# A change to a kernel

A Trainium2 kernel in raw Bass. Each change is traced through the code before it is run; then its result is given, and at the end why.

## The inputs

From the reference program:

~~~python
D_MODEL = 1024
BATCH = 1
SEQ = 1024
DEPTH = 1
HEAD_DIM = 64
MIX_WIDTH = D_MODEL
RWKV_WIDTH = 3 * D_MODEL // 8
LRU_WIDTH = D_MODEL // 4
SBA_WIDTH = MIX_WIDTH - RWKV_WIDTH - LRU_WIDTH
RWKV_HEADS = RWKV_WIDTH // HEAD_DIM
LRU_BLOCKS = LRU_WIDTH // HEAD_DIM
SBA_HEADS = SBA_WIDTH // HEAD_DIM
DECAY_RANK = 64
ICLR_RANK = 64
GATE_RANK = 128
RWKV_GN_EPS = 64e-5
CONV_WIDTH = 4
LRU_C = 8.0
SBA_BLOCK = 128
RWKV_COLS = 3 * RWKV_WIDTH + DECAY_RANK + ICLR_RANK + GATE_RANK
LRU_COLS = 2 * LRU_WIDTH
SBA_COLS = 3 * SBA_WIDTH
IN_COLS = RWKV_COLS + LRU_COLS + SBA_COLS
N_EXPERTS = 16
N_GROUPS = 4
EXPERTS_PER_GROUP = N_EXPERTS // N_GROUPS
TOP_K = 2
D_EXPERT = 512
MOE_BLOCK = 256
ALPHA = (2.0 * DEPTH) ** 0.25
BETA = (8.0 * DEPTH) ** -0.25
LN_EPS = 1e-5
RMS_EPS = 1e-6
kernel_name = 'hymba_rwkv7_rglru_stickbreak_grouped_moe'
~~~

The reference program's inputs, by name, type and shape:

~~~text
x: float32 [1, 1024, 1024]
w_in: float32 [1, 1024, 3072]
shift_mu: float32 [1, 1408]
rwkv_w0: float32 [1, 384]
rwkv_w_up: float32 [1, 64, 384]
rwkv_a0: float32 [1, 384]
rwkv_a_up: float32 [1, 64, 384]
rwkv_g_up: float32 [1, 128, 384]
rwkv_k_k: float32 [1, 384]
rwkv_k_a: float32 [1, 384]
rwkv_r_k: float32 [1, 384]
rwkv_ln_g: float32 [1, 384]
rwkv_ln_b: float32 [1, 384]
lru_conv_w: float32 [1, 4, 256]
lru_conv_b: float32 [1, 256]
lru_wa: float32 [1, 4, 64, 64]
lru_ba: float32 [1, 256]
lru_wx: float32 [1, 4, 64, 64]
lru_bx: float32 [1, 256]
lru_lambda: float32 [1, 256]
lru_norm_g: float32 [1, 256]
sba_norm_g: float32 [1, 384]
w_out: float32 [1, 1024, 1024]
ln1_g: float32 [1, 1024]
ln1_b: float32 [1, 1024]
ln2_g: float32 [1, 1024]
ln2_b: float32 [1, 1024]
router_w: float32 [1024, 16]
router_b: float32 [16]
exp_w_gate: float32 [1, 16, 1024, 512]
exp_w_up: float32 [1, 16, 1024, 512]
exp_w_down: float32 [1, 16, 512, 1024]
~~~

## The kernel

This version passes the check below. Parts that the changes do not touch are left out, as marked.

~~~python
import math
from contextlib import ExitStack
import concourse.bass as bass
from concourse import mybir
F32 = mybir.dt.float32
BF16 = mybir.dt.bfloat16
I32 = mybir.dt.int32
U32 = mybir.dt.uint32
U8 = mybir.dt.uint8
ALU = mybir.AluOpType
ACT = mybir.ActivationFunctionType
AX = mybir.AxisListType
D = 1024
S = 1024
P = 128
NT = S // P
KT = D // P
RW_W, LRU_W, SBA_W = 384, 256, 384
HD = 64
C = 64
NPAIR = RW_W // P
RW_T, LRU_T, SBA_T = 11, 4, 6
# ... lines 23 to 26 left out
HB = 512
E_N, E_G, G_E, E_F = 16, 4, 4, 512
# ... lines 29 to 33 left out
ROWS = S + P
NPE = E_N // 2
MAXR = 2 * S // C + NPE
def wait(e, sem, v):
    if v > 0:
        e.wait_ge(sem, v)
def layer_kernel(nc, t, out):
    ctx = ExitStack()
    with ctx:
        def sb(name, shape, dt=F32):
            return ctx.enter_context(nc.sbuf_tensor(name, shape, dt))
        def sem(name):
            return ctx.enter_context(nc.semaphore(name))
        ident = sb("ident", [P, P])
# ... lines 48 to 54 left out
        restart = sb("restart", [P, S], BF16)
# ... lines 56 to 60 left out
        pc = sb("pc", [P, NPAIR, S // C])
        carry = sb("carry", [P, 2])
        RK = sb("RK", [P, RW_T + 6, S])
        RW = RK[:, 0:RW_T, :]
        KB = RK[:, RW_T:RW_T + 6, :]
        YT = sb("YT", [P, KT, S])
        SQ = sb("SQ", [P, 9, S])
        XS = sb("XS", [P, 12, S])
        TT = sb("TT", [P, 3, S])
        SV = SQ[:, 6:9, :].rearrange("p a b -> p (a b)").rearrange("p (n c) -> p n c", c=SBA_W)
# ... lines 71 to 85 left out
        PS = [ctx.enter_context(nc.psum_tensor(f"PS{i}", [P, 2 * HB], F32)) for i in range(4)]
# ... lines 87 to 91 left out
        s_x = [sem(f"x_or_sums_loaded{i}") for i in range(NT)]
# ... lines 93 to 119 left out
        s_acc, s_put, s_gc = sem("sums_initialized"), sem("scatter_tokens_picked"), sem("block_gate_picked")
        s_hot, s_idp, s_idx, s_x1d = [sem(x) for x in ("dispatch_one_hots", "tokens_in_psum", "block_tokens", "x1_stored")]
        s_pick = sem("block_tokens_picked")
        s_third = [sem(f"weight_thirds_loaded{k}") for k in range(5)]
        s_xg, s_xgp, s_ta, s_td = sem("block_rows"), sem("block_transposed"), sem("xgT_act"), sem("xgT_dve")
        s_g1, s_u1, s_si, s_hd = sem("gate_in_psum"), sem("up_in_psum"), sem("silu_done"), sem("hidden_done")
        s_htp, s_htd, s_y1 = sem("hidden_transposed"), sem("hiddenT_copied"), sem("down_in_psum")
        s_hd2, s_htp2, s_hta = sem("hidden_done_2"), sem("hidden_transposed_2"), sem("hiddenT_copied_2_act")
        s_ya, s_yd, s_ys = sem("y_act"), sem("y_dve"), sem("y_stored")
        s_tick = [sem("sp_passed_wait"), sem("pool_passed_wait")]
# ... lines 130 to 135 stand in the diff
        s_bd, s_ba, s_bt, s_bo = sem("attn_dve"), sem("attn_act"), sem("attnT_copied"), sem("attn_out_copied")
        s_ns = sem("head_squares_act")
        s_na, s_np, s_nd = sem("head_norm_act"), sem("head_norm_pe"), sem("head_norm_dve")
        s_fm, s_fg, s_fq = [sem(f"rwkv_norm_{x}_in_psum") for x in ("means", "gates", "squares")]
        s_f1d, s_f2d, s_f3d, s_f4d = [sem(f"rwkv_norm_{x}") for x in ("centered", "scaled", "biased", "gated")]
        s_fa, s_fb, s_wo2 = sem("rwkv_norm_squared"), sem("rwkv_norm_root"), sem("w_out_late_loaded")
# ... lines 142 to 145 left out
        def proj_sp(e):
            for ct in range(CT):
                if ct >= 4:
                    wait(e, s_pp, ct - 3)
                e.dma_start(XS[:, 8 + ct % 4, :], t["w_in"][ct]).then_inc(s_w[ct % 4], 16)
                if ct < 2:
                    for kt in range(0, 1) if ct == 0 else range(1, KT):
                        e.dma_start(XS[:, kt, :], t["xT"][kt]).then_inc(s_x[kt], 16)
            for k in range(1, 4):
                wait(e, s_pp, CT - 4 + k)
                e.dma_start(XS[:, 8 + k, :], t["w_v"][:, (k - 1) * S:k * S]).then_inc(s_w[k], 16)
        FIRST_PAIR, PAIRS, WHOLE = 2, 6, 2
        XSUM = [SQ[:, 2 * i:2 * i + 2, :].rearrange("p a b -> p (a b)").rearrange("p (k c) -> p k c", k=4) for i in range(4)]
        XQ = {(j, k): XS[:, 4 * j:4 * j + 4, k * HB:(k + 1) * HB] for j in range(2) for k in range(2)}
        WSUM = YT[:, 0:3, :].rearrange("p a b -> p (a b)").rearrange("p (s i c) -> p s i c", s=2, i=3)
        def weights_of(p):
            n = FIRST_PAIR + 2 * p
            a, b = [XS[:, 8 + (n + i) % 4, :] for i in range(2)]
            s1, s2, s4 = [WSUM[:, p % 2, i, :] for i in range(3)]
            return n, a[:, 0:HB], a[:, HB:S], b[:, 0:HB], b[:, HB:S], s1, s2, s4
        def pair_rows(p):
            n = FIRST_PAIR + 2 * p
            return (YT[:, 3 + n, :], YT[:, 4 + n, :]) if n < LRU_T else (YT[:, 7, :], TT[:, 2, :])
        def x_sums(e):
            for kt in range(KT):
                wait(e, s_x[kt], 16)
            e.tensor_tensor(XSUM[0], XQ[0, 1], XQ[0, 0], ALU.subtract).then_inc(s_ts, 1)
            wait(e, s_ts, 1)
            e.tensor_tensor(XSUM[1], XQ[1, 1], XSUM[0], ALU.subtract).then_inc(s_ts, 1)
            e.tensor_tensor(XSUM[2], XQ[1, 1], XQ[0, 1], ALU.subtract).then_inc(s_ts, 1)
            wait(e, s_ts, 2)
            e.tensor_tensor(XSUM[3], XQ[1, 0], XSUM[1], ALU.subtract).then_inc(s_ts, 1)
        def weight_sums(e, p):
# ... lines 179 to 185 left out
            e.tensor_tensor(s2, s1, a1, ALU.subtract).then_inc(s_ss, 1)
            wait(e, s_ss, 4 * p + 2)
            e.tensor_tensor(b1, a1, b1, ALU.subtract).then_inc(s_ss, 1)
            e.tensor_tensor(s4, a2, s2, ALU.subtract).then_inc(s_ss, 1)
# ... lines 190 to 220 left out
        def pair_act(e, p, after):
# ... lines 222 to 225 left out
            e.copy(A[:, 0:HB], quarter(p, 0)).then_inc(s_me, 1)
            after(n)
            after(n + 1)
            if r >= 0:
                wait(e, s_derived, 1)
                wait(e, s_md, 7 * (p + 1))
                for i, x in enumerate((A, B)):
                    e.activation(RW[:, r + i, :], x, ACT.Identity, scale=v1(V_NMU + r + i)).then_inc(s_pa, 1)
        def pair_dve(e, p, after):
# ... lines 235 to 242 left out
            add(A[:, HB:S], 1, A[:, 0:HB])
# ... lines 244 to 248 left out
            add(B[:, 0:HB], 3, A[:, HB:S])
            wait(e, s_mp, 5 * p + 5)
            wait(e, s_md, d0 + 3)
            add(B[:, HB:S], 4, B[:, 0:HB])
            add(A[:, HB:S], 4, A[:, HB:S])
# ... lines 254 to 258 left out
            add(A[:, HB:S], 6, A[:, HB:S])
            if r >= 0:
                for i, x in enumerate((A, B)):
                    wait(e, s_pa, r + i + 1)
                    e.scalar_tensor_tensor(RW[:, r + i, 1:S], x[:, 0:S - 1], v1(V_MU + r + i), RW[:, r + i, 1:S],
# ... lines 264 to 277 left out
        def first_pe(e):
            for kt in range(KT):
                wait(e, s_x[kt], 16)
                for n in range(2):
                    if kt == 0:
                        wait(e, s_w[n], 16)
                    for half in range(2):
                        m = e.matmul(PS[n][:, half * HB:(half + 1) * HB], XS[:, 8 + n, kt * P:(kt + 1) * P],
                                     XS[:, kt, half * HB:(half + 1) * HB], start=kt == 0, stop=kt == KT - 1)
                    if kt == KT - 1:
                        m.then_inc(s_pp, 1)
        def proj_pe(e, n):
            proj_free(e, n)
            acc = PS[n % 2]
            if n < CT:
                wait(e, s_w[n % 4], 16 * (n // 4 + 1))
                for half in range(2):
                    if half and paired(n - 2):
                        wait(e, s_md, 7 * PAIRS)
                    for kt in range(KT):
                        m = e.matmul(acc[:, half * HB:(half + 1) * HB], XS[:, 8 + n % 4, kt * P:(kt + 1) * P],
                                     XS[:, kt, half * HB:(half + 1) * HB], start=kt == 0, stop=kt == KT - 1)
# ... lines 300 to 309 left out
        def proj_act(e, n):
            wait(e, s_pp, n + 1)
            if n < LRU_T:
                e.copy(YT[:, 3 + n, :], PS[n % 2][:, :]).then_inc(s_pe, 1)
            elif n < RW_END:
                r = n - LRU_T
                wait(e, s_derived, 1)
                e.activation(RW[:, r, :], PS[n % 2][:, :], ACT.Identity, scale=v1(V_NMU + r)).then_inc(s_pa, 1)
            elif n < RW_END + NPAIR:
                e.mul(SQ[:, n - RW_END, :], PS[n % 2][:, :], HD ** -0.5).then_inc(s_pe, 1)
            elif n < CT:
                e.copy(SQ[:, n - RW_END, :], PS[n % 2][:, :]).then_inc(s_pe, 1)
            else:
                e.copy(SV[:, n - CT, :], PS[n % 2][:, 0:SBA_W]).then_inc(s_pe, 1)
# ... lines 324 to 328 left out
        def exp_ln(e):
            e.preload_act_table_set("natural_log_exp_and_others")
# ... lines 331 to 335 left out
            def step(ins):
                ins.then_inc(s_ld[u], 1)
                n[0] += 1
                return n[0]
# ... lines 340 to 379 left out
        def lru_act(e, u, part):
            A, B, Cc, Dd, G, X = lru_bufs(u)
            if part == 0:
# ... lines 383 to 388 left out
                e.activation(B, B, ACT.Tanh, scale=0.7978845608028654).then_inc(s_la, 1)
# ... lines 390 to 398 left out
                e.activation(B, Cc, ACT.Tanh, scale=v1(V_C + u)).then_inc(s_la, 1)
                return
            if part == 2:
                wait(e, s_lp, u * LP + 3)
                wait(e, s_la, u * LA + 10)
                e.activation(B, PS[2][:, :], ACT.Ln, scale=1.0 / HD, bias=consts[:, 0:1]).then_inc(s_la, 1)
                wait(e, s_la, u * LA + 11)
                e.activation(B, B, ACT.Exp, scale=-0.5).then_inc(s_la, 1)
# ... lines 407 to 409 left out
            e.activation(Cc, Cc, ACT.Exp, scale=v1(V_NC + u)).then_inc(s_la, 1)
# ... lines 411 to 414 left out
            e.activation(X, B, ACT.Ln, scale=2.0).then_inc(s_la, 1)
            wait(e, s_ld[u], 10)
            wait(e, s_la, u * LA + 8)
            e.activation(A, A, ACT.Exp, scale=0.5).then_inc(s_la, 1)
# ... lines 419 to 451 left out
        def rw_act(e, g, part):
            T1, T2, T3, K, B, Y, r, k, v = rw_bufs(g)
            a0, d0, p0 = g * RA + 1, g * RD, g * RP
            if part == 0:
# ... lines 456 to 467 left out
                e.activation(Y, k, ACT.Square, scale=v1(V_KK + g)).then_inc(s_ra, 1)
                return
            if part == 2:
                wait(e, s_rd, d0 + 7)
                wait(e, s_ra, a0 + 6)
                e.activation(T3, T2, ACT.Exp, scale=-DECAY).then_inc(s_ra, 1)
                wait(e, s_ra, a0 + 7)
                e.activation(T2, T2, ACT.Exp, scale=DECAY).then_inc(s_ra, 1)
# ... lines 476 to 479 left out
            e.activation(Y, Y, ACT.Ln, scale=2.0 ** 16).then_inc(s_ra, 1)
            wait(e, s_ra, a0 + 4)
            e.activation(Y, Y, ACT.Exp, scale=-0.5, bias=consts[:, 1:2]).then_inc(s_ra, 1)
            wait(e, s_rd, d0 + 3)
            wait(e, s_ra, a0 + 5)
            e.activation(T1, T1, ACT.Exp, scale=-DECAY).then_inc(s_ra, 1)
# ... lines 486 to 489 left out
            def step(ins):
                ins.then_inc(s_rd, 1)
                n[0] += 1
# ... lines 493 to 554 left out
        def masks_pool(e):
# ... lines 556 to 564 left out
            for dst, src in const_loads:
                e.dma_start(dst, src).then_inc(s_const, 16)
# ... lines 567 to 569 left out
            def step(ins):
                ins.then_inc(s_own, 1)
                n[0] += 1
                e.wait_ge(s_own, n[0])
# ... lines 574 to 608 left out
        def lam_act(e):
# ... lines 610 to 613 left out
            e.activation(a, a, ACT.Exp, scale=-1.0).then_inc(s_lamc, 1)
# ... lines 615 to 647 left out
        def mats_pool(e):
# ... lines 649 to 655 left out
            for b in range(NB):
# ... lines 657 to 671 left out
                e.tensor_copy(KS[DIAG[1], 1, :], KB[DIAG[1], 1, tk]).then_inc(s_mo, 1)
# ... lines 673 to 823 left out
        def mats_act(e, b):
            yield
            def rows(g, bank):
                wait(e, s_pk, 3 * b + g + 1)
                e.copy(BUF[:, g, KK:KKC + 1, :], RB(bank).rearrange("p (k c) -> p k c", k=4)).then_inc(s_tok, 1)
            def level(lv):
                wait(e, s_pm, b * NM1 + lv)
                e.copy(blocks(M1), spread(PS[2 + lv % 2])).then_inc(s_m1, 1)
# ... lines 832 to 849 left out
            e.copy(JG[:, :, :], PS[3][:, :].rearrange("p (c x) -> p c x", c=2)[:, :, 0:2 * GC]).then_inc(s_wy, 1)
            yield
            wait(e, s_pj, b + 1)
            e.copy(JG[:, :, :], PS[3][:, :].rearrange("p (c x) -> p c x", c=2)[:, :, 0:2 * GC]).then_inc(s_jg, 1)
# ... lines 854 to 938 left out
        def rnorm_root(e, j):
            g, t, O, Y, x, bank, squares = item(j)
            wait(e, s_fq, j + 1)
            e.activation(x, squares, ACT.Ln, scale=1.0 / HD, bias=consts[:, 2:3]).then_inc(s_fb, 1)
            wait(e, s_fb, 2 * j + 1)
            e.activation(x, x, ACT.Exp, scale=-0.5).then_inc(s_fb, 1)
# ... lines 945 to 967 left out
        two = lambda x: x.rearrange("p (h c) -> p h c", h=2)
# ... lines 969 to 972 left out
        heads = [(hh, slice(hh * HD, (hh + 1) * HD)) for hh in range(2)]
        def sba_pe(e, j):
# ... lines 975 to 980 left out
            if step == 3:
# ... lines 982 to 984 left out
                for hh, h in heads:
                    ins = e.matmul(Z[:, hh, 0:w], SQ[h, g, i * P:(i + 1) * P], SQ[h, 3 + g, lo:hi],
# ... lines 987 to 989 left out
            if step in (0, 2):
# ... lines 991 to 993 left out
                for k in range(len(tiles)):
                    ins = e.transpose(PS[1][:, k * P:(k + 1) * P], E2[u % 2][:, hh, k * P:(k + 1) * P], ident[:, :])
# ... lines 996 to 1010 left out
        def sba_turned(e, u, hh):
            if 0 <= u < NU:
# ... lines 1013 to 1015 left out
                e.copy(AT2[u % 2][:, hh, 0:w], PS[1][:, 0:w]).then_inc(s_bt, 1)
        def sba_act(e, j):
# ... lines 1018 to 1025 left out
            if step == 2 and last:
                wait(e, s_bv, u + 1)
                e.copy(YT[:, 5 + g, i * P:(i + 1) * P], PS[1][:, HB + (i % 4) * P:HB + (i % 4 + 1) * P])\
                 .then_inc(s_bo, 1)
            if step == 3:
# ... lines 1031 to 1034 left out
                e.activation(E2[u % 2][:, :, 0:w], Z[:, :, 0:w], ACT.Sigmoid, scale=-1.0).then_inc(s_ba, 1)
# ... lines 1036 to 1055 left out
        def sba_weights(e, u):
# ... lines 1057 to 1060 left out
            if not last:
                e.tensor_tensor(two(carry[:, :]), R[:, :, 0:1], keep[:, :, 0:1], ALU.mult).then_inc(s_bc, 1)
                wait(e, s_bc, carried[u] + 1)
                if w == P:
                    e.tensor_scalar_max(carry[:, :], carry[:, :], ident[:, 0:1]).then_inc(s_bc, 1)
# ... lines 1066 to 1077 left out
        SN = [(TT[:, 2, :], PS[0]), (TT[:, 1, :], PS[0]), (TT[:, 2, :], PS[1])]
        def snorm_square(e, g):
# ... lines 1080 to 1084 left out
            e.activation(SN[g][0], YT[:, 5 + g, :], ACT.Square).then_inc(s_ns, 1)
        def snorm_root(e, g):
            x, sums = SN[g]
            wait(e, s_np, g + 1)
            e.activation(x, sums[:, :], ACT.Ln, scale=1.0 / HD, bias=consts[:, 0:1]).then_inc(s_na, 1)
            wait(e, s_na, 2 * g + 1)
            e.activation(x, x, ACT.Exp, scale=-0.5).then_inc(s_na, 1)
        def snorm_pe(e, g):
            x, sums = SN[g]
# ... lines 1094 to 1096 left out
            heads_sum(e, sums, x).then_inc(s_np, 1)
        def beside_act(e, k):
            if k == 2:
                exp_ln(e)
# ... lines 1101 to 1118 left out
        def snorm_dve(e, g):
            wait(e, s_na, 2 * g + 2)
            e.scalar_tensor_tensor(YT[:, 5 + g, :], YT[:, 5 + g, :], v1(V_SG + g), SN[g][0], ALU.mult, ALU.mult)\
                .then_inc(s_nd, 1)
        WO = [SQ[:, i, :] for i in (5, 6, 7, 0, 3, 1, 4, 2)]
        XR = [KB[:, i, :] for i in (3, 4, 5, 0, 1, 2)]
        LN1 = [SQ[:, 8, :], TT[:, 2, :]]
        LN2 = [XS[:, 0, :], XS[:, 1, :]]
        X1 = RW[:, 0:NT, :]
        X1T = TT[:, 0, :]
        RX = RW[:, 8:11, :].rearrange("p a b -> p (a b)")
        roff = [0]
        def small(n):
            a = roff[0]
            roff[0] += n
            return RX[:, a:a + n]
        ones, onesb, beforeb = small(P), small(P // 2).bitcast(BF16), small(P // 2).bitcast(BF16)
# ... lines 1136 to 1142 stand in the diff
        NCOL = MAXR + 1
        col_iota, row_iota = small(NCOL).bitcast(I32), small(P).bitcast(I32)
        tile_no, row_one, row_trash = small(2 * NT), small(1), small(1)
        block_tok = small(NCOL).bitcast(U32)
# ... lines 1147 to 1152 stand in the diff
        NORM_D, NORM_A = 6, 3
        def over(x, n):
            return x.rearrange("p (m o) -> p m o", o=1).broadcast_to([P, x.shape[1], n])
        def under(x, n):
            return x.rearrange("p (o m) -> p o m", o=1).broadcast_to([P, n, x.shape[1]])
        def out_residual(e, i):
            d0 = NORM_D * i
            x, st, m = XR[i % 6], stats[:, i % 2, :], mv[:, i, :]
# ... lines 1161 to 1171 left out
        def out_shift(e, i):
            m = mv[:, i, :]
# ... lines 1174 to 1189 left out
        def out_root_act(e, i):
            m, d0, a0 = mv[:, i, :], NORM_D * i, NORM_A * i
# ... lines 1192 to 1194 left out
            e.activation(m[:, 2:3], m[:, 2:3], ACT.Exp, scale=-0.5).then_inc(s_n1a, 1)
        def out_norm_act(e, i):
            m, d0, a0 = mv[:, i, :], NORM_D * i, NORM_A * i
            wait(e, s_n1d, d0 + 4)
            wait(e, s_n1a, a0 + 2)
            e.activation(X1[:, i, :], XR[i % 6], ACT.Identity, scale=m[:, 2:3], bias=m[:, 3:4]).then_inc(s_n1a, 1)
        def store_x1(e, i):
            wait(e, s_n1d, NORM_D * (i + 1))
            e.dma_start(x1d[i * P:(i + 1) * P, :], X1[:, i, :]).then_inc(s_x1d, 16)
            if i == 0:
                e.dma_start(x1d[S:ROWS, :], X1[:, i, :]).then_inc(s_x1d, 16)
        def mixed_sp(e):
            for k, kts in enumerate(((3, 4), (5, 6))):
# ... lines 1208 to 1236 left out
        def out_pe(e, i, halves=range(2), kts=OUT_KT):
            for half in halves:
                for kt in kts:
# ... lines 1240 to 1254 left out
                    ins = e.matmul(PS[i % 2][:, half * HB:(half + 1) * HB], YT[:, kt, i * P:(i + 1) * P],
# ... lines 1256 to 1391 left out
        def logits_act(e, i):
            wait(e, s_x1p, i + 1)
            wait(e, s_lg, i)
            e.copy(X1T, PS[2][:, :]).then_inc(s_x1t, 1)
# ... lines 1396 to 1405 left out
        def router_consts_pe(e):
# ... lines 1407 to 1410 left out
            e.matmul(PS[3][:, HB - 2 * E_N:HB], ones, rt_sums, start=True, stop=True).then_inc(s_csp, 1)
# ... lines 1412 to 1415 left out
        def logits_dve(e, i):
            m, l = mv[:, i, :], lg[:, i * E_N:(i + 1) * E_N]
# ... lines 1418 to 1424 left out
        lg, pr, pm, pos = [small(NT * E_N) for _ in range(4)]
        am = small(NT * E_N // 2).bitcast(BF16)
        hi, lo = [small(2 * NT * E_G) for _ in range(2)]
        cand, rank4, either = [small(NT * G_E) for _ in range(3)]
        oh4, top = small(2 * NT * G_E), small(2 * NT * G_E)
        oh12, k16_2 = small(2 * NT * E_N), small(2 * NT * E_N)
        oh1, oh2, k16 = oh12[:, 0:NT * E_N], oh12[:, NT * E_N:], k16_2[:, 0:NT * E_N]
        q1, q2, q3, g4 = [small(NT * E_G) for _ in range(4)]
        c8 = [small(NT) for _ in range(3)]
        halves, key, in_order, zero, row_at, row_of = [small(E_N) for _ in range(6)]
        rounds, r_end, r_sta = [small(NPE) for _ in range(3)]
        ahead_of, holds, weighed = [YT[:, 1, P * k:P * (k + 1)] for k in range(3)]
        pos_i, pos_h = [YT[:, 1, P * k:P * (k + 1)].bitcast(I32) for k in (3, 4)]
        n_int = small(E_N).bitcast(I32)
        place, place_f, empty = small(2 * NT), small(NCOL), small(NCOL)
        place_i, place_b, place_r = [small(2 * NT).bitcast(I32) for _ in range(3)]
        row_hot = YT[:, 3, :].bitcast(BF16)
        col_hot = YT[:, 4, 0:2 * NT * NCOL].bitcast(BF16).rearrange("p (k v c) -> p k v c", v=2, c=NCOL)
        in_col = YT[:, 4, 2 * NT * NCOL:3 * NT * NCOL].bitcast(BF16).rearrange("p (k c) -> p k c", c=NCOL)
        gate_hot = YT[:, 2, 0:3 * NT * NCOL].bitcast(BF16).rearrange("p (k v c) -> p k v c", v=3, c=NCOL)
        gate_bf = YT[:, 2, 3 * NT * NCOL:3 * NT * NCOL + 3 * NT].bitcast(BF16).rearrange("p (v k) -> p v k", v=3)
        assert roff[0] <= 3 * S
        def te(x):
            return x.rearrange("p (i e) -> p i e", e=E_N)
        def router_pool(e):
            wait(e, s_f4d, len(ITEMS))
            e.memset(ones, 1.0)
# ... lines 1452 to 1459 left out
            e.iota(half_row, [[C, 2], [0, NPE]], base=0, channel_multiplier=0, allow_small_or_imprecise_dtypes=True)
            for n in range(NPE):
                r = NPE - 1 if n == 0 else (n - 1) // 2 if n % 2 else NPE - 1 - n // 2
                e.memset(rank_at[:, n:n + 1], float(r))
                e.memset(rank_at[:, NPE + n:NPE + n + 1], float(r + 1 if n else 0))
# ... lines 1465 to 1468 left out
            e.iota(row_trash, [[0, 1]], base=S + 1, channel_multiplier=1, allow_small_or_imprecise_dtypes=True)\
# ... lines 1470 to 1475 left out
        def router_dve(e):
            n = [0]
            def step(ins):
                ins.then_inc(s_q, 1)
                n[0] += 1
                e.wait_ge(s_q, n[0])
# ... lines 1482 to 1485 left out
            TTo(te(lg), te(lg), over(c8[0], E_N), ALU.subtract).then_inc(s_qd, 1)
# ... lines 1487 to 1490 left out
            def go(ins):
                ins.then_inc(s_q, 1)
                n[0] += 1
            go(TTo(duo(hi), quad(pr)[:, :, 0::2], quad(pr)[:, :, 1::2], ALU.max))
            step(TTo(duo(lo), quad(pr)[:, :, 0::2], quad(pr)[:, :, 1::2], ALU.min))
            go(TTo(over(q1, 1), duo(hi)[:, :, 0:1], duo(hi)[:, :, 1:2], ALU.max))
            go(TTo(over(q2, 1), duo(hi)[:, :, 0:1], duo(hi)[:, :, 1:2], ALU.min))
# ... lines 1498 to 1501 left out
            step(TTo(quad(g4), quad(q1), over(c8[0], E_G), ALU.is_equal))
            step(TTo(quad(g4), quad(g4), under(rev4, NT), ALU.mult))
            step(RED(c8[1], quad(g4), AX.X, ALU.max))
            step(TTo(quad(g4), quad(g4), over(c8[1], E_G), ALU.is_equal))
# ... lines 1506 to 1508 left out
            cols = lambda x: x.rearrange("p (i o b) -> p i o b", o=1, b=G_E).broadcast_to([P, NT, G_E, G_E])
            step(TTo(quad(pm), quad(pr), over(g4, G_E), ALU.mult))
            step(RED(quad(cand), turned(pm), AX.X, ALU.add))
            step(TTo(square(k16), rows(cand), cols(cand), ALU.is_ge))
            step(TTo(te(k16), te(k16), under(earlier, NT), ALU.mult))
            step(TTo(square(pm), square(k16), turned(k16), ALU.subtract))
# ... lines 1515 to 1517 left out
            step(TTo(both4(oh4), twice4(rank4),
                     rank_of.rearrange("p (k o b) -> p k o b", k=2, o=1).broadcast_to([P, 2, NT, G_E]), ALU.is_equal))
            step(TTo(either, oh4[:, 0:NT * G_E], oh4[:, NT * G_E:], ALU.add))
            wait(e, s_q, n[0])
            TTo(square(am), rows(g4), cols(either), ALU.mult).then_inc(s_qd, 1)
            for k, oh in enumerate((oh1, oh2)):
                go(TTo(square(oh), rows(g4), cols(oh4[:, k * NT * G_E:(k + 1) * NT * G_E]), ALU.mult))
# ... lines 1525 to 1533 left out
            step(e.tensor_scalar_add(n_int, count, float(C - 1)))
            step(e.tensor_single_scalar(n_int, n_int, 6, ALU.logical_shift_right))
            step(e.tensor_scalar_max(halves, n_int, 1.0))
            step(e.scalar_tensor_tensor(key[:, 1:], halves[:, 1:], float(E_N), rev16[:, 1:], ALU.mult, ALU.add))
            sides = lambda x: x.rearrange("p (s a b) -> p s a b", s=2, b=NPE)
            along = lambda x: x.rearrange("p (s o b) -> p s o b", s=2, o=1).broadcast_to([P, 2, NPE, NPE])
            across = lambda x: x.rearrange("p (s a o) -> p s a o", s=2, o=1).broadcast_to([P, 2, NPE, NPE])
            step(TTo(sides(ahead_of), along(key), across(key), ALU.is_gt))
            step(RED(rank.rearrange("p (s a) -> p s a", s=2), sides(ahead_of), AX.X, ALU.add))
            step(TTo(sides(holds), along(rank), across(rank_at), ALU.is_equal))
            step(TTo(sides(weighed), sides(holds), along(halves), ALU.mult))
            step(RED(in_order.rearrange("p (s a) -> p s a", s=2), sides(weighed), AX.X, ALU.add))
            step(TTo(rounds, in_order[:, 0:NPE], in_order[:, NPE:E_N], ALU.max))
            step(e.tensor_tensor_scan(r_end, rounds, zero[:, 0:NPE], 0.0, ALU.add, ALU.add))
            step(TTo(r_sta, r_end, rounds, ALU.subtract))
            step(e.scalar_tensor_tensor(row_at.rearrange("p (s a) -> p s a", s=2), under(r_sta, 2), float(P),
                                        half_row.rearrange("p (s a) -> p s a", s=2), ALU.mult, ALU.add))
            step(TTo(sides(weighed), holds.rearrange("p (s a b) -> p s b a", s=2, b=NPE), along(row_at), ALU.mult))
# ... lines 1552 to 1555 left out
            step(e.scalar_tensor_tensor(pos, pos_h, float(C), pos_i, ALU.mult, ALU.add))
# ... lines 1557 to 1564 left out
            step(e.tensor_single_scalar(place_r, place_i, P - 1, ALU.bitwise_and))
            rh = row_hot.rearrange("p (k c) -> p k c", c=P)
            step(TTo(in_col, under(col_iota, 2 * NT), over(place_b, NCOL), ALU.is_equal))
            e.tensor_scalar_mul(col_hot[:, :, 0, :], in_col, row_one)
            step(TTo(col_hot[:, :, 1, :], in_col, over(tile_no, NCOL), ALU.mult))
            for k in range(2):
# ... lines 1571 to 1577 stand in the diff
            both_gates = gate.rearrange("p k i -> p (k i)")
            step(e.tensor_copy(gate_bf[:, 0, :], both_gates))
            step(TTo(gate_rest, both_gates, gate_bf[:, 0, :], ALU.subtract))
            step(e.tensor_copy(gate_bf[:, 1, :], gate_rest))
            step(TTo(gate_rest, gate_rest, gate_bf[:, 1, :], ALU.subtract))
            step(e.tensor_copy(gate_bf[:, 2, :], gate_rest))
            wait(e, s_idp, 1)
            step(e.tensor_copy(place_f, PS[2][:, 256:256 + NCOL]))
            step(e.tensor_scalar(empty, place_f, 0.0, row_trash, ALU.is_equal, ALU.mult))
            step(e.scalar_tensor_tensor(place_f, PS[2][:, 256 + NCOL:256 + 2 * NCOL], float(P), place_f, ALU.mult,
                                        ALU.add))
            e.scalar_tensor_tensor(block_tok, place_f, -1.0, empty, ALU.add, ALU.add).then_inc(s_idx, 1)
# ... lines 1590 to 1593 left out
            step(e.tensor_copy(block_gate, PS[2][:, HB:HB + NCOL]))
            step(TTo(block_gate, block_gate, PS[2][:, HB + NCOL:HB + 2 * NCOL], ALU.add))
            TTo(block_gate, block_gate, PS[2][:, HB + 2 * NCOL:HB + 3 * NCOL], ALU.add).then_inc(s_gates, 1)
# ... lines 1597 to 1621 left out
            ins.then_inc(s_gp, 1)
        x1d = nc.dram_tensor("x1d", (ROWS, D), F32).ap()
        sums = nc.dram_tensor("sums", (ROWS, D), F32).ap()
        flat = lambda x: x.rearrange("p a b -> p (a b)")
        THIRDS = [[[flat(XS[:, 0:4, :])], [flat(SQ[:, 0:4, :])]],
                  [[flat(XS[:, 4:8, :])], [flat(SQ[:, 4:8, :])]],
# ... lines 1628 to 1634 stand in the diff
            j = n % 3
            w, width = t[("w_gate", "w_upx", "w_down")[j]], (E_F, E_F, D)[j]
            src = (w[x] if isinstance(x, int) else w[bass.ds(x, 1)].rearrange("o a b -> (o a) b"))
            src = src.rearrange("(a p) f -> p a f", p=P)
            at = 0
            for piece in THIRDS[n % 5][k]:
                rows = piece.shape[1] // width
                e.dma_start(piece.rearrange("p (a f) -> p a f", f=width), src[:, at:at + rows, :])\
# ... lines 1643 to 1651 left out
        def table(e, at, hi, lo=0):
            return e.value_load(tab[0:1, at:at + 1], min_val=lo, max_val=hi)
        def all_rounds(e):
            return e.Fori(0, table(e, NPE, MAXR, NPE))
        def ahead(e, *sems):
            for x in sems:
                e.sem_inc(x)
        def moe_sp(e):
            for i in range(4, NT):
                store_x1(e, i)
            for i in range(NT):
                wait(e, s_scaled, i + 1)
                e.dma_start(sums[i * P:(i + 1) * P, :], X1[:, i, :]).then_inc(s_acc, 16)
            wait(e, s_tab, 1)
            for n in range(3 * NPE):
                pair = n // 3
                if n == 3:
                    wait(e, s_acc, 16 * NT)
                    wait(e, s_ys, 16)
                if n >= 5:
                    before_it = n - 5
                    r = table(e, before_it // 3 + 1, MAXR, 1)
                    if before_it % 3 == 2:
                        e.wait_ge(s_y1, r + 1)
                    else:
                        e.wait_ge((s_g1, s_u1)[before_it % 3], r)
                    e.sem_inc(s_tick[0])
                if n == 1:
                    wait(e, s_xg, 16)
                for k in range(2):
                    if pair or k:
                        load_third(e, n, k, table(e, E_N + NPE * k + pair, E_N - 1))
            r = table(e, NPE - 1, MAXR, 1)
            e.wait_ge(s_y1, r + 1)
# ... lines 1686 to 1693 stand in the diff
        def moe_pool(e):
            e.wait_ge(s_scaled, 1)
            e.dma_start(sums[S:ROWS, :], X1[:, 0, :]).then_inc(s_ys, 16)
            e.wait_ge(s_idx, 1)
            e.wait_ge(s_x1d, 16 * (NT + 1))
            e.tensor_copy(cur_tok, block_tok[:, 0:1]).then_inc(s_pick, 1)
            e.wait_ge(s_pick, 1)
            e.indirect_dma_start(Xg, None, x1d, bass.IndirectOffsetOnAxis(cur_tok, 0)).then_inc(s_xg, 16)
# ... lines 1702 to 1708 stand in the diff
                e.sem_inc(s_tick[1])
                e.indirect_dma_start(Xg, None, x1d, bass.IndirectOffsetOnAxis(cur_tok, 0)).then_inc(s_xg, 16)
                e.wait_ge(s_ys, i * 16)
                e.tensor_copy(put_tok, block_tok[:, bass.ds(i - 1, 1)]).then_inc(s_put, 1)
                e.wait_ge(s_put, i)
                e.wait_ge(s_ya, i + 1)
                e.wait_ge(s_yd, i + 1)
# ... lines 1716 to 1721 stand in the diff
            if half == 1:
                ins.then_inc(s_xgp, 1)
        def two_experts(e, acc, rows, n, at, start, stop):
            for k, r in enumerate(DIAG):
                ins = e.matmul(acc[r, :], rows[:, r], third_cols(n, k, at, HB), start=start, stop=stop)
            return ins
        def moe_pe(e):
            ahead(e, s_xgp, s_htp, s_htp2, s_y1)
            keep_clock(e, PS[0][:, 0:HB], 16)
            e.wait_ge(s_xg, 16)
# ... lines 1732 to 1734 left out
            def body(i, pair):
                n = 3 * pair
# ... lines 1737 to 1739 left out
                e.wait_ge(s_hd2, i + 1)
                for kt in range(KT):
                    ins = two_experts(e, PS[0][:, 0:HB], XgT[:, kt * P:(kt + 1) * P], n, kt * E_F, kt == 0, kt == KT - 1)
                ins.then_inc(s_g1, 1)
# ... lines 1744 to 1747 left out
                ins.then_inc(s_u1, 1)
                e.wait_ge(s_xg, 16 * (i + 2))
                xg_transposes(e, 0)
                e.wait_ge(s_hd, i + 2)
                e.wait_ge(s_htd, i + 1)
                for f in range(2):
                    ins = e.transpose(PS[2][:, f * P:(f + 1) * P], Hh[:, f * P:(f + 1) * P], ident[:, :])
                ins.then_inc(s_htp, 1)
                e.wait_ge(s_hd2, i + 2)
                e.wait_ge(s_hta, i + 1)
                for f in range(2, FT):
                    ins = e.transpose(PS[2][:, f * P + HB - 2 * P:(f + 1) * P + HB - 2 * P], Hh[:, f * P:(f + 1) * P],
                                      ident[:, :])
                ins.then_inc(s_htp2, 1)
                xg_transposes(e, 1)
                e.wait_ge(s_third[(n + 2) % 5], third_loaded(n + 2))
                e.wait_ge(s_ya, i + 1)
                e.wait_ge(s_yd, i + 1)
                e.wait_ge(s_htd, i + 2)
                for half in range(2):
                    for f in range(FT):
                        if half == 0 and f == 2:
                            e.wait_ge(s_hta, i + 2)
                        ins = two_experts(e, PS[3][:, half * HB:(half + 1) * HB], HhT[:, f * P:(f + 1) * P], n + 2,
# ... lines 1772 to 1779 stand in the diff
            e.wait_ge(s_xgp, 2)
            e.copy(XgT[:, 0:HB], PS[1][:, 0:HB]).then_inc(s_ta, 1)
            def body(i):
                e.wait_ge(s_g1, i + 1)
                e.wait_ge(s_hd2, i + 1)
                e.activation(Sg, PS[0][:, 0:HB], ACT.Silu).then_inc(s_si, 1)
                e.wait_ge(s_htp2, i + 2)
                e.wait_ge(s_y1, i + 1)
                e.copy(HhT[:, 2 * P:4 * P], PS[2][:, HB:HB + 2 * P]).then_inc(s_hta, 1)
                e.wait_ge(s_xgp, i + 3)
                e.copy(XgT[:, 0:HB], PS[1][:, 0:HB]).then_inc(s_ta, 1)
                e.wait_ge(s_y1, i + 2)
# ... lines 1792 to 1804 stand in the diff
                e.wait_ge(s_htp2, i + 1)
                for f, done in ((0, s_hd), (2, s_hd2)):
                    e.tensor_tensor(Hh[:, f * P:(f + 2) * P], Sg[:, f * P:(f + 2) * P],
                                    PS[0][:, HB + f * P:HB + (f + 2) * P], ALU.mult).then_inc(done, 1)
                e.wait_ge(s_htp, i + 2)
                e.wait_ge(s_y1, i + 1)
                e.tensor_copy(HhT[:, 0:2 * P], PS[2][:, 0:2 * P]).then_inc(s_htd, 1)
                e.wait_ge(s_xgp, i + 3)
                e.tensor_copy(XgT[:, HB:2 * HB], PS[1][:, HB:2 * HB]).then_inc(s_td, 1)
                e.wait_ge(s_ya, i + 1)
                e.wait_ge(s_yd, i + 1)
                e.tensor_copy(cur_gate, block_gate[:, bass.ds(i, 1)]).then_inc(s_gc, 1)
                e.wait_ge(s_gc, i + 1)
# ... lines 1818 to 1827 stand in the diff
            for half in range(2):
                ins = e.bn_stats(st[:, 6 * half:6 * half + 6], x[:, half * HB:(half + 1) * HB])
            ins.then_inc(s_f1, 1)
            wait(e, s_f1, 2 * i + 1)
# ... lines 1832 to 1838 stand in the diff
            e.mul(m[:, 0:1], m[:, 3:4], 1.0 / D).then_inc(s_f2, 1)
            wait(e, s_f2, 3 * n + 2)
            e.activation(spare, x, ACT.Square, scale=-1.0, bias=m[:, 0:1], accum_out=m[:, 1:2]).then_inc(s_f2, 1)
        def final_root(e, i):
            m = mv[:, i, :]
            if i < BY_DVE:
                wait(e, s_f1, 2 * (i + 1))
            else:
                wait(e, s_f2, 3 * (i - BY_DVE + 1))
            e.activation(m[:, 2:3], m[:, 1:2], ACT.Ln, scale=1.0 if i < BY_DVE else 1.0 / D, bias=consts[:, 3:4])\
# ... lines 1849 to 1877 stand in the diff
            mixed_sp(e)
            moe_sp(e)
            final_sp(e)
        @block.gpsimd
        def _(e):
            masks_pool(e)
# ... lines 1884 to 1894 left out
        for g, n in enumerate(RW_AT):
# ... lines 1896 to 1900 left out
        def _(e):
# ... lines 1902 to 1907 left out
                    pair_act(e, pair_at(n), after)
                elif not paired(n):
                    proj_act(e, n)
                    after(n)
            for b in range(NB):
                side_by_side(mats_act, sba_act, beside_act, e, b)
# ... lines 1914 to 1921 stand in the diff
            x_sums(e)
            lru = [lru_dve(e, u) for u in range(2)]
            def after(n):
                for u in LRU_DVE_AFTER.get(n, ()):
                    next(lru[u], None)
# ... lines 1927 to 1929 left out
                proj_dve(e, r)
            for g in range(NPAIR):
                rw_dve(e, g)
            for b in range(NB):
                side_by_side(mats_dve, sba_dve, beside_dve, e, b, LEAD)
# ... lines 1935 to 1941 stand in the diff
                for f, *args in PE_AFTER.get(n, ()):
                    f(e, *args)
            first_pe(e)
            for n in range(FIRST_PAIR, CT + NT):
                if pair_at(n) is not None:
# ... lines 1947 to 1955 left out
def lay_out(inputs, np):
# ... lines 1957 to 1963 left out
    order = [*range(RW_T, RW_END), *range(RW_T), *range(RW_END, CT)]
    a = {
        "x": f["x"][0],
        "xT": f["x"][0].T.reshape(KT, P, S),
# ... lines 1968 to 1982 left out
def kernel(**inputs):
# ... lines 1984 to 1990 left out
    out = nc.dram_tensor("out", (1, S, D), F32, kind="ExternalOutput").ap()
# ... lines 1992 to 1994 left out
~~~

## The check

Each version is built for the chip and then run in the instruction-level simulator with its race detector on. The run must end, and the outputs must be finite and agree with the reference within bounds. A version can fail by a data race, a semaphore race, a deadlock, NaN or inf, wrong values, a read of memory that it has not written, or a refusal by the build. The simulator fills memory that was never written with NaN and refuses most reads of bytes that still belong to an earlier tile.

## Change 1, to the kernel above

~~~diff
--- before.py
+++ after.py
@@ -130,6 +130,7 @@
         s_l2, s_n2a, s_out, s_scaled = sem("norm2_consts"), sem("norm2_act"), sem("out_stored"), sem("x1_scaled")
         s_f1, s_f2, s_f3, s_f4 = [sem(f"norm2_{x}") for x in ("moments_dve", "moments_act", "times_gain", "plus_bias")]
         s_init = sem("identities_set")
+        s_same, s_samep, s_ug = sem("last_tokens_dve"), sem("last_tokens_pe"), sem("last_rows_moved")
         s_tl, s_ul = sem("inverse_level"), sem("inverse_transposed_level")
         s_bz, s_bx, s_bv = sem("z_in_psum"), sem("attn_transposed"), sem("attn_v_in_psum")
         s_bc = sem("attn_carry_kept")
@@ -1136,7 +1137,7 @@
         rt_w = small(KT * E_N)
         rt_b = small(E_N)
         rt_bias, rt_sums, rt_const = small(KT * E_N), small(2 * E_N), small(2 * E_N)
-        stats, mv = small(2 * 12).rearrange("p (b c) -> p b c", b=2), small(NT * 4).rearrange("p (b c) -> p b c", b=NT)
+        stats, mv = small(2 * 12).rearrange("p (b c) -> p b c", b=2), small((NT + 2) * 4).rearrange("p (b c) -> p b c", b=NT + 2)
         gate = small(2 * NT).rearrange("p (k i) -> p k i", k=2)
         gate_rest = small(2 * NT)
         tab = small(64).bitcast(I32)
@@ -1147,6 +1148,8 @@
         block_gate = small(NCOL)
         cur_tok, put_tok = small(1).bitcast(U32), small(1).bitcast(U32)
         cur_gate = small(1)
+        last_tok, last_at = small(2), small(2)
+        last_rows = small(2).bitcast(U32)
         rev4, rev16 = small(G_E), small(E_N)
         earlier, rank_of = small(G_E * G_E), small(2 * G_E)
         rank, rank_at, e_iota, half_row = [small(E_N) for _ in range(4)]
@@ -1571,7 +1574,8 @@
                 TTo(rh[:, k * NT:(k + 1) * NT, :], under(row_iota, NT), over(place_r[:, k * NT:(k + 1) * NT], P),
                     ALU.is_equal).then_inc(s_hot, 1)
             step(e.tensor_copy(tab[:, 0:NPE], r_sta))
-            step(e.tensor_copy(tab[:, NPE:NPE + 1], r_end[:, NPE - 1:NPE]))
+            go(e.tensor_copy(tab[:, NPE:NPE + 1], r_end[:, NPE - 1:NPE]))
+            go(e.tensor_scalar_add(tab[:, NPE + 1:NPE + 2], r_end[:, NPE - 1:NPE], -2.0))
             step(TTo(sides(weighed), sides(holds), along(e_iota), ALU.mult))
             step(RED(in_order.rearrange("p (s a) -> p s a", s=2), sides(weighed), AX.X, ALU.add))
             e.tensor_copy(tab[:, E_N:2 * E_N], in_order).then_inc(s_tab, 1)
@@ -1628,7 +1632,13 @@
                   [[flat(XS[:, 8:12, :])], [flat(KB[:, 0:4, :])]],
                   [[flat(RW[:, 0:4, :])], [flat(RW[:, 4:8, :])]],
                   [[flat(KB[:, 4:6, :]), flat(TT[:, 0:2, :])], [flat(YT[:, 5:8, :]), SQ[:, 8, :]]]]
-        FIN = [XS[:, 2, :], XS[:, 3, :], *[SQ[:, i, :] for i in range(4)], KB[:, 4, :], KB[:, 5, :]]
+        FIN = [XS[:, 2, :], XS[:, 3, :], *[SQ[:, i, :] for i in range(4)], KB[:, 4, :], KB[:, 5, :],
+               YT[:, 6, :], YT[:, 7, :]]
+        LAST_Y = YT[:, 5, :]
+        LAST_SUMS = [PS[0], PS[1]]
+        last_diag = YT[:, 3, HB:HB + 2 * P]
+        rows_across = PS[2][:, HB - 2 * P:HB]
+        same = [SQ[:, 8, 2 * P * k:2 * P * (k + 1)] for k in range(2)]
         Xg, XgT, Yb = YT[:, 0, :], YT[:, 1, :], YT[:, 4, :]
         Sg, Hh, HhT = YT[:, 2, 0:HB], YT[:, 2, HB:2 * HB], YT[:, 3, 0:HB]
         def load_third(e, n, k, x):
@@ -1686,8 +1696,8 @@
             e.sem_inc(s_tick[0])
             for k in range(2):
                 e.dma_start(LN2[k], t["ln"][2 + k:3 + k, :].broadcast_to([P, D])).then_inc(s_l2, 16)
-            total = table(e, NPE, MAXR, NPE)
-            e.wait_ge(s_ys, total * 16 + 16)
+            added = table(e, NPE + 1, MAXR, NPE - 2)
+            e.wait_ge(s_ys, added * 16 + 16)
             e.sem_inc(s_tick[0])
             for i in range(NT):
                 e.dma_start(FIN[i], sums[i * P:(i + 1) * P, :]).then_inc(s_x[i], 16)
@@ -1702,7 +1712,7 @@
             wait(e, s_tab, 1)
             total = table(e, NPE, MAXR, NPE)
             e.wait_ge(s_acc, 16 * NT)
-            with e.Fori(1, total + 1) as i:
+            with e.Fori(1, total - 1) as i:
                 e.wait_ge(s_xgp, i + 1)
                 e.tensor_copy(cur_tok, block_tok[:, bass.ds(i, 1)]).then_inc(s_pick, 1)
                 e.wait_ge(s_pick, i + 1)
@@ -1716,6 +1726,26 @@
                 e.sem_inc(s_tick[1])
                 e.indirect_dma_start(sums, bass.IndirectOffsetOnAxis(put_tok, 0), Yb, None, compute_op=ALU.add)\
                  .then_inc(s_ys, 16)
+            for i in (total - 1, total):
+                e.wait_ge(s_xgp, i + 1)
+                e.tensor_copy(cur_tok, block_tok[:, bass.ds(i, 1)]).then_inc(s_pick, 1)
+                e.wait_ge(s_pick, i + 1)
+                e.sem_inc(s_tick[1])
+                e.indirect_dma_start(Xg, None, x1d, bass.IndirectOffsetOnAxis(cur_tok, 0)).then_inc(s_xg, 16)
+            e.wait_ge(s_same, 3)
+            e.wait_ge(s_l2, 32)
+            added = table(e, NPE + 1, MAXR, NPE - 2)
+            e.wait_ge(s_ys, added * 16 + 16)
+            e.sem_inc(s_tick[1])
+            for k in range(2):
+                e.indirect_dma_start(FIN[NT + k], None, sums, bass.IndirectOffsetOnAxis(last_rows[:, k:k + 1], 0))\
+                 .then_inc(s_ug, 16)
+            e.wait_ge(s_out, 16 * NT)
+            for k in range(2):
+                e.wait_ge(s_f4, NT + k + 1)
+                e.wait_ge(s_ug, 32 + 16 * k)
+                e.indirect_dma_start(out[0], bass.IndirectOffsetOnAxis(last_rows[:, k:k + 1], 0), FIN[NT + k], None)\
+                 .then_inc(s_ug, 16)
         def xg_transposes(e, half):
             for kt in range(half * KT // 2, (half + 1) * KT // 2):
                 ins = e.transpose(PS[1][:, kt * P:(kt + 1) * P], Xg[:, kt * P:(kt + 1) * P], ident[:, :])
@@ -1772,8 +1802,27 @@
                                           f * D + half * HB, f == 0, f == FT - 1)
                 ins.then_inc(s_y1, 1)
             for pair in range(NPE):
+                if pair == NPE - 1:
+                    e.wait_ge(s_same, 4)
+                    e.matmul(rows_across, ones, last_diag, start=True, stop=True).then_inc(s_samep, 1)
                 with e.Fori(table(e, pair, MAXR), table(e, pair + 1, MAXR, 1)) as i:
                     body(i, pair)
+            def last_sums(acc, k, src, half, y):
+                return e.matmul(acc[:, half * HB:(half + 1) * HB], same[src][:, k * P:(k + 1) * P],
+                                y[:, half * HB:(half + 1) * HB], start=src == 0, stop=src == 1)
+            total = table(e, NPE, MAXR, NPE)
+            e.wait_ge(s_same, 6)
+            for half in range(2):
+                last_sums(LAST_SUMS[0], 0, 0, half, Yb)
+            e.wait_ge(s_ya, total + 1)
+            e.wait_ge(s_yd, total + 1)
+            for half in range(2):
+                ins = last_sums(LAST_SUMS[0], 0, 1, half, LAST_Y)
+            ins.then_inc(s_samep, 1)
+            for half in range(2):
+                for src, y in enumerate((Yb, LAST_Y)):
+                    ins = last_sums(LAST_SUMS[1], 1, src, half, y)
+            ins.then_inc(s_samep, 1)
         def moe_act(e):
             ahead(e, s_ya, s_hta)
             wait(e, s_tab, 1)
@@ -1792,13 +1841,44 @@
                 e.wait_ge(s_ys, i * 16 + 16)
                 e.wait_ge(s_gc, i + 1)
                 e.activation(Yb[:, 0:HB], PS[3][:, 0:HB], ACT.Copy, scale=cur_gate).then_inc(s_ya, 1)
-            with all_rounds(e) as i:
+            total = table(e, NPE, MAXR, NPE)
+            with e.Fori(0, total - 1) as i:
                 body(i)
+            for i in range(BY_DVE, BY_DVE + 2):
+                final_moments_act(e, i)
+            e.wait_ge(s_g1, total)
+            e.wait_ge(s_hd2, total)
+            e.activation(Sg, PS[0][:, 0:HB], ACT.Silu).then_inc(s_si, 1)
+            exp_ln(e)
+            for i in range(BY_DVE + 2):
+                final_root(e, i)
+            final_moments_act(e, BY_DVE + 2)
+            e.wait_ge(s_htp2, total + 1)
+            e.wait_ge(s_y1, total)
+            e.copy(HhT[:, 2 * P:4 * P], PS[2][:, HB:HB + 2 * P]).then_inc(s_hta, 1)
+            final_root(e, BY_DVE + 2)
+            for i in range(BY_DVE + 3, NT):
+                final_moments_act(e, i)
+                final_root(e, i)
+            e.wait_ge(s_y1, total + 1)
+            e.wait_ge(s_gc, total)
+            e.activation(LAST_Y[:, 0:HB], PS[3][:, 0:HB], ACT.Copy, scale=cur_gate).then_inc(s_ya, 1)
+            for i in range(NT, NT + 2):
+                final_moments_act(e, i)
+                final_root(e, i)
         def moe_dve(e):
             ahead(e, s_hd, s_hd2, s_yd, s_htd)
             wait(e, s_gates, 1)
             e.wait_ge(s_xgp, 2)
             e.tensor_copy(XgT[:, HB:2 * HB], PS[1][:, HB:2 * HB]).then_inc(s_td, 1)
+            total = table(e, NPE, MAXR, NPE)
+            e.tensor_copy(last_tok, block_tok[:, bass.ds(total - 2, 2)]).then_inc(s_same, 1)
+            e.wait_ge(s_same, 1)
+            e.scalar_tensor_tensor(last_at, last_tok, float(S), last_tok, ALU.is_lt, ALU.mult).then_inc(s_same, 1)
+            e.wait_ge(s_same, 2)
+            e.tensor_copy(last_rows, last_at).then_inc(s_same, 1)
+            e.tensor_scalar_mul(last_diag[:, 0:P], ident[:, :], last_at[:, 0:1])
+            e.tensor_scalar_mul(last_diag[:, P:2 * P], ident[:, :], last_at[:, 1:2]).then_inc(s_same, 1)
             def body(i):
                 e.wait_ge(s_u1, i + 1)
                 e.wait_ge(s_si, i + 1)
@@ -1818,10 +1898,59 @@
                 e.wait_ge(s_y1, i + 2)
                 e.wait_ge(s_ys, i * 16 + 16)
                 e.tensor_scalar_mul(Yb[:, HB:2 * HB], PS[3][:, HB:2 * HB], cur_gate).then_inc(s_yd, 1)
-            with all_rounds(e) as i:
+            with e.Fori(0, total - 1) as i:
                 body(i)
+            wait(e, s_l2, 32)
+            wait(e, s_samep, 1)
+            for k in range(2):
+                e.tensor_scalar(same[k], rows_across, last_tok[:, k:k + 1], None, ALU.is_equal).then_inc(s_same, 1)
+            for i in range(BY_DVE):
+                final_moments_dve(e, i)
+            for i in range(BY_DVE):
+                final_gain(e, i)
+            for i in range(BY_DVE):
+                final_bias(e, i)
+            e.wait_ge(s_u1, total)
+            e.wait_ge(s_si, total)
+            e.wait_ge(s_htp2, total)
+            for f, done in ((0, s_hd), (2, s_hd2)):
+                e.tensor_tensor(Hh[:, f * P:(f + 2) * P], Sg[:, f * P:(f + 2) * P],
+                                PS[0][:, HB + f * P:HB + (f + 2) * P], ALU.mult).then_inc(done, 1)
+            e.wait_ge(s_htp, total + 1)
+            e.wait_ge(s_y1, total)
+            e.tensor_copy(HhT[:, 0:2 * P], PS[2][:, 0:2 * P]).then_inc(s_htd, 1)
+            e.wait_ge(s_ya, total)
+            e.wait_ge(s_yd, total)
+            e.tensor_copy(cur_gate, block_gate[:, bass.ds(total - 1, 1)]).then_inc(s_gc, 1)
+            for i in range(BY_DVE, BY_DVE + 2):
+                final_gain(e, i)
+                final_bias(e, i)
+            final_gain(e, BY_DVE + 2)
+            e.wait_ge(s_gc, total)
+            e.wait_ge(s_y1, total + 1)
+            e.tensor_scalar_mul(LAST_Y[:, HB:2 * HB], PS[3][:, HB:2 * HB], cur_gate).then_inc(s_yd, 1)
+            final_bias(e, BY_DVE + 2)
+            for k in range(2):
+                final_gain(e, NT - 2 + k)
+                final_bias(e, NT - 2 + k)
+                last_rows_dve(e, k)
+            for i in range(NT, NT + 2):
+                final_gain(e, i)
+                final_bias(e, i)
         BY_DVE = 3
-        spare = SQ[:, 4, :]
+        spare = TT[:, 0, :]
+        def moments_ready(e, i):
+            if i < NT:
+                wait(e, s_x[i], 32)
+            else:
+                wait(e, s_same, 6 + 2 * (i - NT + 1))
+        def last_rows_dve(e, k):
+            x = FIN[NT + k]
+            wait(e, s_samep, 2 + k)
+            wait(e, s_ug, 32)
+            for half in range(2):
+                cols = slice(half * HB, (half + 1) * HB)
+                e.tensor_tensor(x[:, cols], x[:, cols], LAST_SUMS[k][:, cols], ALU.add).then_inc(s_same, 1)
         def final_moments_dve(e, i):
             x, st, m = FIN[i], stats[:, i % 2, :], mv[:, i, :]
             wait(e, s_x[i], 32)
@@ -1832,7 +1961,7 @@
             e.bn_aggr(m[:, 0:2], st).then_inc(s_f1, 1)
         def final_moments_act(e, i):
             x, m, n = FIN[i], mv[:, i, :], i - BY_DVE
-            wait(e, s_x[i], 32)
+            moments_ready(e, i)
             wait(e, s_f2, 3 * n)
             e.activation(spare, x, ACT.Identity, accum_out=m[:, 3:4]).then_inc(s_f2, 1)
             wait(e, s_f2, 3 * n + 1)
@@ -1849,29 +1978,24 @@
              .then_inc(s_n2a, 1)
             wait(e, s_n2a, 2 * i + 1)
             e.activation(m[:, 2:3], m[:, 2:3], ACT.Exp, scale=-0.5).then_inc(s_n2a, 1)
-        def final_apply(e, i):
+        def final_gain(e, i):
+            x, m = FIN[i], mv[:, i, :]
+            if i < BY_DVE:
+                wait(e, s_f1, 2 * (i + 1))
+            else:
+                wait(e, s_f2, 3 * (i - BY_DVE + 1))
+            e.scalar_tensor_tensor(x, x, m[:, 0:1], LN2[0], ALU.subtract, ALU.mult).then_inc(s_f3, 1)
+        def final_bias(e, i):
             x, m = FIN[i], mv[:, i, :]
             wait(e, s_n2a, 2 * (i + 1))
-            e.scalar_tensor_tensor(x, x, m[:, 0:1], LN2[0], ALU.subtract, ALU.mult).then_inc(s_f3, 1)
             wait(e, s_f3, i + 1)
             e.scalar_tensor_tensor(x, x, m[:, 2:3], LN2[1], ALU.mult, ALU.add).then_inc(s_f4, 1)
-        def final_dve(e):
-            e.wait_ge(s_l2, 32)
-            for i in range(BY_DVE):
-                final_moments_dve(e, i)
-            for i in range(NT):
-                final_apply(e, i)
-        def final_act(e):
-            for i in range(BY_DVE):
-                final_root(e, i)
-            for i in range(BY_DVE, NT):
-                final_moments_act(e, i)
-                final_root(e, i)
         def final_sp(e):
             for i in range(NT):
                 wait(e, s_f4, i + 1)
                 e.dma_start(out[0, i * P:(i + 1) * P, :], FIN[i]).then_inc(s_out, 16)
             e.wait_ge(s_out, 16 * NT)
+            e.wait_ge(s_ug, 16 * 4)
         @block.sync
         def _(e):
             proj_sp(e)
@@ -1914,8 +2038,6 @@
             after_delta_act(e)
             router_act(e)
             moe_act(e)
-            exp_ln(e)
-            final_act(e)
         @block.vector
         def _(e):
             masks_dve(e)
@@ -1935,7 +2057,6 @@
             after_delta_dve(e)
             router_dve(e)
             moe_dve(e)
-            final_dve(e)
         @block.tensor
         def _(e):
             def after(n):
~~~

### Trace

1. The hunks, in order.
- New semaphores `s_same`, `s_samep`, `s_ug`.
- `mv` grows to 10 slots; `last_tok`, `last_at`, `last_rows` are added in `RX`.
- `router_dve`: `tab[NPE+1]` = total−2; one `step` becomes two `go`.
- `FIN[8]`, `FIN[9]` = `YT[:,6]`, `YT[:,7]`; `LAST_Y` = `YT[:,5]`; `LAST_SUMS` = PS[0], PS[1]; `last_diag` = `YT[:,3,512:768]`; `rows_across` = `PS[2][:,256:512]`; `same` = `SQ[:,8,0:512]`.
- `moe_sp`: the FIN loads wait for total−2 scatters, not total.
- `moe_pool`: loop ends at total−2; two gathers peeled; gather and scatter of the last rows.
- `moe_pe`: `rows_across` matmul before pair 7; `last_sums` after the loops.
- `moe_act`, `moe_dve`: last round peeled, with the final norm interleaved; `spare` moves to `TT[:,0]`.
- `final_apply` is split; `final_sp` also waits for `s_ug` 64.

Below, T = total. `halves` is at least 1, so every pair has at least one round and T ≥ 8.

2. The `rows_across` matmul. It writes PS[2] columns 256:512, which lie in the first bank of PS[2]. DVE reads that bank in `e.tensor_copy(HhT[:, 0:2 * P], PS[2][:, 0:2 * P]).then_inc(s_htd, 1)`. The matmul sits between PE round a (last of pair 6) and round a+1. Has the DVE copy of round a finished? PE's `body(a)` holds `e.wait_ge(s_htd, i + 2)` before the down matmuls. `ahead` gives 1 and the round-i copy brings `s_htd` to i+2, so a+2 means that copy is done. The next copy waits on `s_htp` a+3, raised by later transposes. Closed on both sides.

3. The read of `rows_across` by the two `is_equal` ops, after the DVE loop (rounds 0..T−2). Columns 256:512 are not written again: the transposes write 0:256, and for f=2,3 they write 512:768. The Trainium skill (PSUM — Partial Sum Buffer) says a first matmul clears bits, not data, so the values stay. Can PE write the same bank during the read? The round T−1 transposes into columns 0:256 wait `s_hd` ≥ T+1. DVE raises that in its peeled block, after the `is_equal` ops on its FIFO queue and after the `final_*` waits. The round T−2 transposes were awaited by DVE through `s_htp` ≥ T. No overlap. Each op has one PSUM tensor input and an fp32 SBUF pointer scalar, which is legal.

4. `s_same` by hand: copy 1, `last_at` 2, `last_rows` 3, second `last_diag` 4, `same[0]` 5, `same[1]` 6, `last_rows_dve(0)` 7 and 8, `last_rows_dve(1)` 9 and 10. Pool waits 3, PE waits 4 and 6, and `moments_ready` waits 8 for i=8 and 10 for i=9. Only DVE increments it. `s_samep` runs 1, 2, 3, and `last_rows_dve` waits 2+k. The counts agree.

5. Aliases with weight thirds. Pair 7 uses n=21,22,23, so slots 1,2,3; slot 4 last holds n=19 and slot 0 last holds n=20. `same`, `LAST_Y`, `FIN[6..9]` and `spare` lie in slot 4; `FIN[0..5]` and LN2 lie in slot 0.
- n=20 is the pair 6 down weight. SP waits `s_y1` ≥ r+1 with r = `tab[7]` before the LN2 loads, so all rounds before pair 7 are done.
- `same` is written after `wait(e, s_l2, 32)`, and Pool waits `s_l2` 32 before the `FIN[8]` and `FIN[9]` gathers.
- `spare` is first written after `s_x[3]` ≥ 32, whose load SP issues after that wait.
- `last_diag` is written early in `YT[:,3,512:768]`, inside `row_hot`. It follows `wait(e, s_gates, 1)`; the PE reads of `row_hot` are in left-out lines, and the printed chain through `s_idp` and the gate reads of PS[2] precedes it.

6. `Yb` and the scatters. `s_ys` starts at 16 and Pool trip i=1..T−2 scatters round i−1, ending at 16(T−2)+16. Round T−2 writes `Yb` after `s_ys` ≥ 16(T−2)+16, exactly the final value. SP and Pool wait for that same value before reading `sums`. PE reads `Yb` after `s_same` 6, which covers the DVE half by queue order. For the ACT half, `cur_gate` aside, PE's `body(T−1)` holds `e.wait_ge(s_ya, i + 1)` = T, the round T−2 write. `LAST_Y` is covered by `s_ya` and `s_yd` ≥ T+1.

7. PSUM for `last_sums`.
- PS[0], both banks: the round T−1 Silu precedes the DVE multiplies (`s_si` ≥ T), and PE awaited `s_hd2` ≥ T+1. Free.
- Groups: each half is its own bank, with `start` at src 0 and the add at src 1, and no start between them on that bank.
- PS[1]: the peeled ACT and DVE blocks drop the `XgT` copy. The last reads are in round T−2, raising `s_ta` and `s_td`. PE's left-out lines 1737–1739 hold the waits before it reads `XgT`. Independently, PE waits `s_ya` and `s_yd` ≥ T+1 before the PS[1] matmuls, and those come later on both queues. Safe.

8. Deadlock search. ACT's `final_moments_act(3)` needs SP's loads, which need T−2 scatters; those need only rounds up to T−3.
- DVE `final_moments_dve(0..2)` and `final_gain(0..2)` need only DVE and SP. `final_bias(0..2)` needs `s_n2a` up to 6. ACT reaches the roots after `s_g1` ≥ T and `s_hd2` ≥ T. `s_hd2` is T after DVE round T−2, and PE's gate matmul waits for the same value. No cycle.
- ACT `s_htp2` ≥ T+1 needs the DVE multiplies, which follow the biases just freed. ACT then finishes roots 5–7 and the `LAST_Y` half.
- DVE's `last_rows_dve(0)` needs `s_samep` 2, which needs both `LAST_Y` halves, already issued on both queues, and `s_ug` 32.
- The peeled gathers i=T−1 and T wait `s_xgp` T and T+1; PE round T−1 needs `s_xg` 16(T+1): 1 + (T−2) + 2 = T+1 gathers.
- `s_f2`, `s_n2a`, `s_f3` and `s_f4` run in index order 0..9, and each has one engine.

9. `s_ug`. Two gathers give 32, and only the full 32 is awaited. Scatter 0 waits 32, scatter 1 waits 48, so they are serialised, both after `s_out` 128. SP waits 64.

10. Values. `rows_across[p, k·128+j]` = `last_at[j,k]`. `same[src][p, kP+j]` is 1 where `last_tok[p,src]` equals `last_at[j,k]`. The matmul sums over p the rows of both last rounds for token j. Empty rows have `last_tok` ≥ S (S + partition), so `last_at` = 0, and they never match as sources. As destinations they gather row 0 and receive the same sums as token 0, so they recompute its correct output. Repeated indices in the output scatter therefore carry identical data. The Trainium skill (DMA: Bandwidth & Descriptors) warns that indices must be unique and that one writer's data is kept; here any writer gives the right row. Whether the simulator refuses repeats is not shown in the printed lines.

11. The two `go` writes touch different `tab` columns, and the following `step` waits for the full count before `s_tab` is raised.

12. Weighing. No fault is certain on any schedule. The riskiest new accesses are the `rows_across` bank, closed by `e.wait_ge(s_htd, i + 2)` and the `s_hd` wait, and the repeated row 0 in the output scatter, closed in value by step 10. A small risk remains in that repeat and in the build of register arithmetic. The forecast is a pass.

Verdict before the run: it passes the check (chance of passing: 66 in 100).

### Result

The version passed the check. It also gave the right result on a Trainium2 chip.

## Why change 1 passed

A near version failed with a data race:

~~~text
RaceCondition: Single-core race (core 0)
WRITE(out) without proper synchronization with prior op WRITE(out) that updates last_rows_moved to 48, but this WRITE only waited on last_rows_moved >= 32. Both are SDMA packets (numbered per (queue, engine) ring, over the whole run, in the order their producers registered them): prior is packets on SWDGE queue 0 (qPoolDynamic) engines 5,6,7 (#48 on engine 0); current is packets on SWDGE queue 0 (qPoolDynamic) engines 0,1,2,3,4,5,6,7,8,9,10,11,12,13,14,15 (#49 on engine 0): the two DMAs spray these bytes over their engines differently (or the simulator does not know which engine moves which by [cut]
[cut]
~~~

From that version to this one:

~~~diff
--- before.py
+++ after.py
@@ -1744,4 +1744,5 @@
             for k in range(2):
                 e.wait_ge(s_f4, NT + k + 1)
+                e.wait_ge(s_ug, 32 + 16 * k)
                 e.indirect_dma_start(out[0], bass.IndirectOffsetOnAxis(last_rows[:, k:k + 1], 0), FIN[NT + k], None)\
                  .then_inc(s_ug, 16)
~~~

The weakest place is the end of `moe_pool`, where two indirect DMAs scatter `FIN[NT + k]` into `out[0]` at `last_rows[:, k:k + 1]`. The two index columns can name one row. `last_at` = (`last_tok` < S) · `last_tok` sends every empty slot to row 0, and a token may stand in both last rounds.

The deciding rule is on the Trainium skill page DMA: Bandwidth & Descriptors: DMAs on one queue are not ordered, and only the full completion increment says that the data landed. The message applies it to write against write.

`s_ug` counts 16 and 32 for the two gathers, 48 for scatter k=0 and 64 for scatter k=1. `e.wait_ge(s_ug, 32 + 16 * k)` makes k=1 wait for 48.

The near version lacks that line. Its message names a `WRITE(out)` that "only waited on last_rows_moved >= 32" against the one "that updates last_rows_moved to 48", which are scatters k=1 and k=0. The 32 likely reached Pool through `s_f4`, since DVE passes `wait(e, s_ug, 32)` in `last_rows_dve` first.

Against SP's plain stores, `e.wait_ge(s_out, 16 * NT)` does the ordering. Shared rows likely carry equal values, so harm on a chip without the line is open (not run).

The trace in hindsight. Step 9 decided it, with 32, 48 and 64 counted right; step 12 left that pair out of the riskiest accesses.

Step 10 holds. As sources, empty slots have `last_tok` ≥ S, which equals no `last_at`; as destinations, their `last_at` = 0 matches token 0, as the step states. Step 8 is loose in one place: `s_f2` is raised only for indices 3..9, since `final_moments_act` never runs for 0..2; the order it claims still holds.

Step 5 rested on left-out lines for the PE reads of `row_hot`. The simulator accepted row 0 repeated within one scatter if slots were empty, the register arithmetic built, and the chip run was right; the skill page still asks for unique indices.

To carry over. When a change adds two indirect scatters into one DRAM tensor with data-dependent indices, check that the second waits for the first's full completion count on its semaphore; issuing both from one queue does not order them.
